# Transformer block with feed-forward, convolutional, gated linear, sparse and retention mixers

A Trainium2 kernel in Tile, and a series of changes to it. Each change is traced through the code, then its result is given.

The kernel keeps 256 tokens as two tiles of 128 in `h` and runs feed-forward layers and three mixers, adding each result back to `h`. Weights stream in chunks through the `raws` pool and are handed out by `nxt`, which also runs the callables in `side` so that vector work falls between projections. A projection multiplies high and low float32r parts with `mm3` into PSUM banks of tag `pb`, of which there are eight, and ScalarE and VectorE evacuate them into tiles of tags `s4`, `s2` and `x8`. In `second`, an indexer sums weighted relu scores of eight heads into a score tile, removes the 64 largest in eight rounds and turns them into the mask `kb` for the attention softmax. Tile supplies the semaphores between engines and gives each tile its slot at its first write.

## The inputs

The reference program's inputs, by name, type and shape:

~~~text
x: float32 [1, 256, 1024]
norm_g: float32 [2, 6, 1024]
ffn1_w_in: float32 [2, 1024, 5632]
ffn1_w_out: float32 [2, 2816, 1024]
ffn2_w_in: float32 [2, 1024, 5632]
ffn2_w_out: float32 [2, 2816, 1024]
hyb_w_in: float32 [1, 1024, 2560]
hyb_w_out: float32 [1, 1024, 1024]
conv_dw_w: float32 [1, 31, 512]
conv_dw_b: float32 [1, 512]
conv_ln_g: float32 [1, 512]
conv_ln_b: float32 [1, 512]
gla_w_in: float32 [1, 1024, 3088]
gla_w_gate: float32 [1, 16, 512]
gla_b_gate: float32 [1, 512]
gla_norm_g: float32 [1, 256]
gla_w_out: float32 [1, 1024, 1024]
c_2: float32 [1, 1024]
w_ada_2: float32 [1024, 6144]
b_ada_2: float32 [6144]
norm1_w_2: float32 [1024]
w_in_2: float32 [1024, 7240]
w_attn_proj_2: float32 [512, 1024]
w_ret_proj_2: float32 [1024, 1024]
gn_w_2: float32 [1024]
w_out_2: float32 [1024, 1024]
norm2_w_2: float32 [1024]
w_ffn_gate_2: float32 [1024, 2816]
w_ffn_up_2: float32 [1024, 2816]
w_ffn_down_2: float32 [2816, 1024]
final_norm_w_2: float32 [1024]
~~~

## The kernel

This version passes the check below. Parts that the changes do not touch are left out, as marked.

~~~python
from contextlib import ExitStack
import numpy as np
import concourse.bass as bass
import concourse.tile as tile
from concourse import mybir
from concourse._compat import with_exitstack
F32 = mybir.dt.float32
F32R = mybir.dt.float32r
U8 = mybir.dt.uint8
AF = mybir.ActivationFunctionType
ALU = mybir.AluOpType
AX = mybir.AxisListType.X
S = 256
D = 1024
FF = 2816
NJ = FF // 256
EPS = 1e-6
NEG = -1e30
CW = 31
WCH = 1024
NRAW = 4
NS4 = 28
NS2 = 16
NH = 3
TB = (5, 6)
KO = (0, 4, 1, 5, 2, 6, 3, 7)
TD, TP, TC = (3, 2), 3, ((5, 6), (4, 6), (3, 6), (4, 6))
PRE = (1, 1, 2)
PRT = ((0, 0, 0), (1, 0, 0))
PRF = (0, 0, 2)
CT, CS = (2, 2), (0, 1)
CU = (0, 1, 2)
DEPTH = (14, (12, 9), (10, 10), (10, 10))
NT = 2
LO, CL = ((1, 0), (1, 1)), 1
SV = 3
NA = 3
LC = (1, 2, 1, 2, 2, 2, 2, 2)
NW = 8
KS = (1, 3, 5, 7)
TE = (2, 0, 4, 4)
HL = ((1, 1),)
W2 = dict(qa=0, ka=512, va=1024, iq=1536, ik=2048, iw=2112, qr=2120, kr=2632,
          vr=3144, gr=4168, ga=5192, gb=6216)
def constants():
    c = {}
    i = np.arange(128)
    c["c_ntri"] = -(i[:, None] >= i[None, :]).astype(np.float32)
    zm = np.zeros((128, 384), np.float32)
    zm[:, :128] = np.where(i[:, None] < i[None, :], 0.0, NEG)
    zm[:, 256:] = zm[:, :128]
    c["c_zmask"] = zm
    c["c_causal"] = np.where(i[None, :] <= i[:, None], 0.0, NEG).astype(np.float32)
    sel = np.zeros((128, 8, 128), np.float32)
    t = i[None, :]
    j = i[:, None]
    for l in range(7):
        n = 64 >> l
        up = (t // n) % 2 == 1
        s = j
        sel[:, 1 + l] = ((s // (2 * n) == t // (2 * n)) & ((s // n) % 2 == 0) & up).astype(np.float32)
    sel[:, 0] = (i[:, None] == i[None, :]).astype(np.float32)
    lev = np.stack([np.stack([(j <= t) & (j // 64 == t // 64)] * 2, 1), np.stack([j > t, j <= t], 1)], 2)
    c["c_lev"] = lev.reshape(128, 2, 256).astype(np.float32) / np.float32(16.0)
    c["c_sel"] = sel
    c["c_fold"] = (i[:, None] % 32 == i[None, :] % 32).astype(np.float32)
    pos = np.arange(S, dtype=np.float32)
    inv = (1.0 / (np.float32(500000.0) ** (np.arange(0, 16, 2, dtype=np.float32) / np.float32(16)))).astype(np.float32)
    ang = (pos[:, None] * inv[None, :]).astype(np.float32)
    cos, sin = np.cos(ang).astype(np.float32).T, np.sin(ang).astype(np.float32).T
    rc = np.ones((128, S), np.float32)
    rs = np.zeros((128, S), np.float32)
    for b in (0, 64):
        rc[b:b + 8] = cos
        rc[b + 8:b + 16] = cos
        rs[b:b + 8] = -sin
        rs[b + 8:b + 16] = sin
    c["c_rope"] = np.stack([rc, rs], 1)
    inv = (1.0 / (np.float32(10000.0) ** (np.arange(0, 128, 2, dtype=np.float32) / np.float32(128)))).astype(np.float32)
    ang = (pos[:, None] * inv[None, :]).astype(np.float32)
    cos, sin = np.cos(ang).astype(np.float32).T, np.sin(ang).astype(np.float32).T
    c["c_rot"] = np.stack([np.tile(cos, (2, 1)), np.tile(sin, (2, 1))], 1)
    lg = np.log(np.float32(1.0) - np.float32(2.0) ** (-5.0 - np.arange(4, dtype=np.float32))).astype(np.float32)
    dec = np.zeros((128, 4, 384), np.float32)
    diff = (t - j).astype(np.float32)
    for h in range(4):
        a = np.where(diff >= 0, np.exp(lg[h] * np.maximum(diff, 0)), 0.0)
        dec[:, h, :128] = a
        dec[:, h, 256:] = a
        dec[:, h, 128:256] = np.exp(lg[h] * (127.0 - j)) * np.exp(lg[h] * (t + 1.0))
    c["c_dec"] = (dec * np.float32(128 ** -0.5)).astype(np.float32)
    return {k: np.ascontiguousarray(v, dtype=np.float32) for k, v in c.items()}
def weight_plan(a):
    plan = []
    def cols(name, w, c0, n, k0=0, nk=8):
        plan.append((name, w[k0 * 128:(k0 + nk) * 128, c0:c0 + n].rearrange("(k p) c -> p k c", p=128), nk, n))
    def tall(name, w, c0):
        for k0 in (0, 4):
            cols(name, w, c0, 256, k0, 4)
    def wide(name, w, c0=0, n=1024, nk=8):
        for cc in range(c0, c0 + n, 512):
            for k0 in range(0, nk, 2):
                cols(name, w, cc, 512, k0, 2)
    def tail(name, w):
        for k0 in range(0, 8, 2):
            for cc in (0, 512):
                cols(name, w, cc, 512, k0, 2)
# ... lines 108 to 162 left out
class Norm:
    def __init__(self, xh, xl):
        self.h, self.l = xh, xl
        self.r = None
        self.rb = None
@with_exitstack
def block_kernel(ctx: ExitStack, tc: tile.TileContext, a: dict, out: bass.AP, upto: int = 99):
    nc = tc.nc
    pe, act, dve, pool = nc.tensor, nc.scalar, nc.vector, nc.gpsimd
    const = ctx.enter_context(tc.tile_pool(name="const", bufs=1))
    raws = ctx.enter_context(tc.tile_pool(name="raws", bufs=NRAW))
    sm = ctx.enter_context(tc.tile_pool(name="sm", bufs=4))
    wk = ctx.enter_context(tc.tile_pool(name="wk", bufs=1))
    ps = ctx.enter_context(tc.tile_pool(name="ps", bufs=8, space=bass.MemoryType.PSUM))
    ctx.enter_context(tc.manual_schedule())
    def pb():
        return ps.tile([128, 512], F32, tag="pb", name="pb")
    def pp():
        return [pb(), pb()]
    def x8(shape, dt=F32R, name="x8"):
        return wk.tile(shape, dt, tag="x8", name=name, bufs=4)
    def s4(shape, dt=F32, name="s4"):
        return wk.tile(shape, dt, tag="s4", name=name, bufs=NS4)
    def s2(shape, dt=F32, name="s2"):
        return wk.tile(shape, dt, tag="s2", name=name, bufs=NS2)
# ... lines 188 to 191 left out
    def feed_dma(n):
        while pos["dma"] < min(n, len(plan)):
            i = pos["dma"]
            _, src, nk, n_ = plan[i]
            r = raws.tile([128, WCH], F32, tag="raw", name="raw")
# ... lines 197 to 199 left out
    def feed_cv(n, lo_on=dve):
        while pos["cv"] < min(n, len(plan)):
# ... lines 202 to 218 left out
            pos["cv"] += 1
    def nxt(*names, ahead=True):
        i = pos["use"]
        for d_, nm in enumerate(names):
            assert plan[i + d_][0] == nm, (plan[i + d_][0], nm)
        n = i + len(names)
        feed_cv(max(n, min(i - 1 + pos["depth"], pos["cv"] + len(names) + 1)) if ahead else n)
        pos["use"] += len(names)
        for _ in names:
            for f in list(side):
                f()
        r = [cv_t.pop(i + d_) for d_ in range(len(names))]
        return r if len(r) > 1 else r[0]
    def catch_up(n, lo_on=dve):
        feed_cv(min(pos["use"] - 1 + pos["depth"], pos["cv"] + n), lo_on)
    def mm3(o, lh, ll, rh, rl, start, stop):
        pe.matmul(o, lh, rh, start=start, stop=False)
        pe.matmul(o, lh, rl, start=False, stop=False)
        pe.matmul(o, ll, rh, start=False, stop=stop)
    def tsl(t):
        return slice(t * 128, (t + 1) * 128)
    rows = const.tile([128, 3, 128], F32, name="rows")
    cols_ = const.tile([128, 3, 128], F32, name="cols")
    ident = const.tile([128, 128], F32, name="ident")
    ones = const.tile([128, 128], F32, name="ones")
    h = const.tile([128, 2, D], F32, name="h")
# ... lines 245 to 254 left out
    eps = const.tile([128, 1], F32, name="eps")
    dve.memset(eps, EPS)
    mhalf = const.tile([128, 4], F32, name="mhalf")
    dve.memset(mhalf, -0.5)
    def row_load(b, r0, src):
        pool.dma_start(rows[r0:r0 + src.shape[0], b, :], src)
    def col_load(b, n):
        p0 = pb()
        pe.transpose(p0[:, :n], rows[:n, b, :], ident[:n, :n])
        dve.tensor_copy(cols_[:, b, :n], p0[:, :n])
# ... lines 265 to 273 left out
    def gcol(l, n):
        c0 = (l * 6 + n) * 8
        return cols_[:, 0, c0:c0 + 8]
    def brow(src):
        t = s4([128, D], name="brow")
        pool.dma_start(t, bass.AP(tensor=src.tensor, offset=src.offset, ap=[[0, 128], [1, D]]))
        return t
    def rsqrt1(eng, ss, m, neps):
        v = sm.tile([128, 1], F32, tag="rs_v", name="rs_v")
        y = sm.tile([128, 1], F32, tag="rs_y", name="rs_y")
# ... lines 284 to 287 left out
    def rsqrtn(v, n):
        y = sm.tile([128, n], F32, tag="rn_y", name="rn_y")
        pool.tensor_tensor(y, v, mhalf[:, :n], op=ALU.pow)
        return y
    def sumsq1(ss, i, src, scale=1.0):
        sq = s2([128, 512], name="sq")
        act.activation(sq, src, AF.Square, scale=scale, accum_out=ss[:, i:i + 1])
    def sumsq(src2):
        ss = sm.tile([128, 2], F32, tag="ss", name="ss")
# ... lines 297 to 299 left out
    def add_normed(t, f, gb, m, rin=None):
        tm = [s2([128, 512], name="tm") for _ in range(2)]
        def gain(i):
# ... lines 303 to 305 left out
            else:
                dve.scalar_tensor_tensor(tm[i], in0=f[i], scalar=rin, in1=g_, op0=ALU.mult, op1=ALU.mult)
        def add(i):
            hv = h[:, t, i * 512:(i + 1) * 512]
            dve.scalar_tensor_tensor(hv, in0=tm[i], scalar=r, in1=hv, op0=ALU.mult, op1=ALU.add)
        ss = sm.tile([128, 2], F32, tag="ss", name="ss")
# ... lines 312 to 328 left out
    def h_trans(nz, t, halves):
        if 0 in halves:
            nz.p = pp()
        for i in halves:
            for k in range(4):
                c0 = i * 512 + k * 128
                pe.transpose(nz.p[i][:, k * 128:(k + 1) * 128], h[:, t, c0:c0 + 128], ident)
    class Lazy:
        early = False
        def __init__(self, g):
            self.g = g
            self.x = Norm(x8([128, 8, S], name="xh"), x8([128, 8, S], name="xl"))
            self.x.r = [None, None]
        def trans(self, t, halves=(0, 1)):
            h_trans(self, t, halves)
        def spread(self, t=0):
            pass
        def evac(self, t):
            for k in KO:
                self.evac1(t, k)
        def evac1(self, t, k):
                x, sl = self.x, tsl(t)
                pk = self.p[k // 4][:, (k % 4) * 128:(k % 4 + 1) * 128]
                gk = self.g[:, k:k + 1]
                act.activation(x.h[:, k, sl], pk, AF.Copy, scale=gk)
                dve.scalar_tensor_tensor(x.l[:, k, sl], in0=pk, scalar=gk, in1=x.h[:, k, sl],
                                         op0=ALU.mult, op1=ALU.subtract)
        def scale(self, t):
            ss = sumsq([h[:, t, :512], h[:, t, 512:]])
            self.x.r[t] = rsqrt1(pool, ss, 5, D * EPS)
        def rows(self):
            p = pb()
            for t in range(2):
                pe.transpose(p[:, tsl(t)], self.x.r[t].to_broadcast([128, 128]), ident)
            self.x.rb = s2([128, S], name="rb")
            dve.tensor_copy(self.x.rb, p[:, :S])
    class Shifted:
        early = True
        def __init__(self, g, shift, fill):
            self.g, self.sh, self.fill = g, shift, fill
            self.x = Norm(x8([128, 8, S], name="xh"), x8([128, 8, S], name="xl"))
        def trans(self, t, halves=(0, 1)):
            h_trans(self, t, halves)
            if 1 not in halves:
                return
            self.r = rsqrt1(dve, sumsq([h[:, t, :512], h[:, t, 512:]]), 5, D * EPS)
            self.pg = [s2([128, 4, 128], name="pg") for _ in range(2)]
            for k in range(8):
                act.activation(self.pg[k // 4][:, k % 4], self.p[k // 4][:, (k % 4) * 128:(k % 4 + 1) * 128], AF.Copy,
                               scale=self.g[:, k:k + 1])
        def spread(self, t=0):
            if t:
                self.late = self.fill[1]()
            self.q = pb()
            pe.transpose(self.q[:, :128], self.r.to_broadcast([128, 128]), ident)
        def evac(self, t):
            x, sl = self.x, tsl(t)
            rb = self.q[:, None, :128]
            def scaled(k0, k1):
                v = self.pg[k0 // 4][:, k0 % 4:k0 % 4 + k1 - k0]
                dve.tensor_tensor(v, v, rb.to_broadcast([128, k1 - k0, 128]), op=ALU.mult)
            scaled(0, 1)
            scaled(1, 4)
# ... lines 392 to 399 left out
            (self.late if t else self.fill[0]())()
        def scale(self, t):
            pass
        def rows(self):
            pass
    def boundary(pieces, fin, nz, pre):
# ... lines 406 to 429 left out
        catch_up(CU[1])
    def rows_T(t, src, xh, xl, halves=(0, 1)):
        sl = tsl(t)
        p = {i: pb() for i in halves}
        for i in halves:
            for k in range(4):
                pe.transpose(p[i][:, k * 128:(k + 1) * 128], src[:, (4 * i + k) * 128:(4 * i + k + 1) * 128], ident)
        for i in halves:
            pk = p[i].rearrange("p (k c) -> p k c", k=4)
            act.activation(xh[:, 4 * i:4 * i + 4, sl], pk, AF.Copy)
            dve.tensor_tensor(xl[:, 4 * i:4 * i + 4, sl], pk, xh[:, 4 * i:4 * i + 4, sl], op=ALU.subtract)
    def split_sb(hi, lo, full):
        act.activation(hi, full, AF.Copy)
        dve.tensor_tensor(lo, full, hi, op=ALU.subtract)
    def wproj2(o, chs, x):
        for i in range(2):
            cs = slice(i * 128, (i + 1) * 128)
            for half in range(2):
                for k in range(4):
                    kk = 4 * half + k
                    mm3(o[:, i * S:(i + 1) * S], chs[half][0][:, k, cs], chs[half][1][:, k, cs],
                        x.h[:, kk], x.l[:, kk], kk == 0, kk == 7)
    def wp(name, x):
        p = pb()
        wproj2(p, nxt(name, name), x)
        return p
    def two(z):
        return z.rearrange("p (c s) -> p c s", c=2)
    def bc2(z):
        return z[:, None, :].to_broadcast([128, 2, S])
    def smm(o, t, ch, k0, nk, xh, xl):
        for k in range(ch[0].shape[1]):
            kk = k0 + k
            mm3(o, xh[:, kk, tsl(t)], xl[:, kk, tsl(t)], ch[0][:, k], ch[1][:, k], kk == 0, kk == nk - 1)
    def sproj(o, name, xh, xl, nk=8):
        for k0 in range(0, nk, 2):
            ch = nxt(name)
            for t in range(2):
                smm(o(t), t, ch, k0, nk, xh, xl)
    def sproj_ab(o, name, xh, xl, nk=8, mid=None):
        chs = nxt(*[name] * (nk // 2), ahead=mid is None)
        for t in range(2):
            for i, ch in enumerate(chs):
                if t == 0 and i == nk // 2 - 1 and mid:
                    mid.trans(1, [0])
                smm(o(t), t, ch, 2 * i, nk, xh, xl)
            if t == 0 and mid:
                mid.trans(1, [1])
                mid.evac(1)
                mid.scale(1)
                catch_up(CU[2])
    def sproj_tail(name, xh, xl):
        f = [[None, None], [None, None]]
        pos["depth"] = DEPTH[0]
        todo = {t: {n: [0, 1, 2, 3] for n in range(2)} for t in range(2)}
        chs = {}
        def bank(t, n):
            f[t][n] = f[t][n] or pb()
            return f[t][n]
        def one(t, n, i):
            smm(bank(t, n), t, chs[i][n], 2 * i, 8, xh, xl)
        def part(leave=(), low_last=False):
            i = len(chs)
            chs[i] = nxt(name, name)
            tn = [(t, n) for t in range(2) for n in range(2) if (t, n) not in leave]
            for t, n in tn:
                todo[t][n].remove(i)
                if not low_last:
                    one(t, n, i)
            for low in range(2 if low_last else 0):
                for t, n in tn:
                    o = bank(t, n)
                    for k in range(2):
                        kk = 2 * i + k
                        hi, lo = (z[:, k] for z in chs[i][n])
                        if low:
                            pe.matmul(o, xl[:, kk, tsl(t)], hi, start=False, stop=kk == 7)
                        else:
                            pe.matmul(o, xh[:, kk, tsl(t)], hi, start=kk == 0, stop=False)
                            pe.matmul(o, xh[:, kk, tsl(t)], lo, start=False, stop=False)
        def pieces():
            i0 = len(chs)
            cs = nxt(*[name] * (2 * (4 - i0)), ahead=False)
            for i in range(i0, 4):
                chs[i] = cs[2 * (i - i0):2 * (i - i0) + 2]
            return lambda t: [(lambda n=n, i=i: one(t, n, i)) for n in range(2) for i in todo[t][n]]
        return f, part, pieces
    mod = const.tile([128, 48], F32, name="mod")
    part = const.tile([128, 192], F32, name="part")
    sc = const.tile([128, 8], F32, name="sc")
    ada = {"i": 0, "acc": None}
    w_ada = a["w_ada_2"]
    NAD = 96
    def ada_step():
# ... lines 524 to 533 left out
        else:
            dve.scalar_tensor_tensor(ada["acc"], in0=t, scalar=sc[:, kt:kt + 1], in1=ada["acc"],
                                     op0=ALU.mult, op1=ALU.add)
        if kt == 7:
            tr = s2([128, 512], name="adatr")
# ... lines 539 to 544 left out
    def ada_sum():
        if "fold" in ada:
# ... lines 547 to 549 left out
            for g in range(4):
                ps_ = slice(32 * g, 32 * g + 32)
                dve.tensor_tensor(mod[ps_], pv[ps_, :, g], cols_[ps_, 2, 36:84], op=ALU.add)
    def gate_row(c0):
        g = s4([128, D], name="gate")
        def products(n):
# ... lines 556 to 561 left out
    def ffn(nz, each=None):
# ... lines 563 to 639 left out
        def pieces(t):
            def part(j, n):
                for i in range(2):
                    fpart(j, i, cho[2 * (j - NJ + NH) + i], t, n)
            return [(lambda j=j, n=n: part(j, n)) for n in range(2) for j in range(NJ - NH, NJ)]
        return f, pieces
    def even_mixer(nz):
# ... lines 647 to 702 left out
        calls = []
        def conv_some(n=None, m=TP):
            if n is None:
                n = TD[len(calls) % len(TD)]
                calls.append(n)
            for q, n_ in ((dq, n), (aq, m)):
                for _ in range(min(n_, len(q))):
                    tap(*q.pop(0))
# ... lines 711 to 741 left out
        def logits(hp, pz, last):
            for i in range(2):
                pe.matmul(pz[i][:, :384], idr, zmask, start=True, stop=False)
            for c0, c1, s_ in ((0, 256, 0), (256, 384, 128)):
                for i in range(2):
                    o = 64 * i
                    pe.matmul(pz[i][:, c0:c1], kT[o:o + 64, hp, s_:s_ + 128], qT[o:o + 64, hp, s_:],
                              start=False, stop=last and c0 > 0)
        def z_(hp):
            pz = pp()
            logits(hp, pz, True)
            st[hp] = pz
        def e_(hp):
            pz = st[hp]
            e = s4([128, 2, 384], name="ze")
            for i in range(2):
                act.activation(e[:, i], pz[i][:, :384], AF.Abs)
            act.activation(e, e, AF.Exp, scale=-1.0)
            act.activation(e, e, AF.Ln, bias=1.0)
            conv_some(TE[hp], 0)
            for i in range(2):
                dve.scalar_tensor_tensor(e[:, i], in0=pz[i][:, :384], scalar=0.0, in1=e[:, i],
                                         op0=ALU.max, op1=ALU.add)
            st[hp] = pz, e
        def c_(hp):
            pz, e = st[hp]
            w = s4([128, 2, 384], name="zw")
            logits(hp, pz, False)
            for i in range(2):
                pe.matmul(pz[i][:, 0:256], ntri, e[:, i, 0:256], start=False, stop=False)
                pe.matmul(pz[i][:, 128:256], nones, e[:, i, 256:384], start=False, stop=False)
                pe.matmul(pz[i][:, 256:384], ntri, e[:, i, 256:384], start=False, stop=True)
            for i in range(2):
                act.activation(w[:, i], pz[i][:, :384], AF.Exp)
            st[hp] = w
        def o_(hp):
            w = st.pop(hp)
            po = pb()
            for i in range(2):
                o = 64 * i
                hs = slice((2 * hp + i) * 64, (2 * hp + i + 1) * 64)
                pe.matmul(po[o:o + 64, 0:256], v[:, 0, hs], w[:, i, :256], start=True, stop=False)
                pe.matmul(po[o:o + 64, 128:256], v[:, 1, hs], w[:, i, 256:], start=False, stop=True)
            act.activation(mh[:, hp], po[:, :S], AF.Copy)
            dve.tensor_tensor(ml[:, hp], po[:, :S], mh[:, hp], op=ALU.subtract)
# ... lines 787 to 794 left out
        def conv_var():
            pq.append(pb())
            for c in range(4):
                pe.matmul(pq[0][:, :S], mean1, y2[:, c], start=c == 0, stop=c == 3)
            rs = s2([128, S], name="rs")
            act.activation(rs, pq[0][:, :S], AF.Ln, bias=eps)
            act.activation(rs, rs, AF.Exp, scale=-0.5)
            act.preload_act_table_set("silu_and_others")
            t = s2([128, S], name="rst")
            dve.scalar_tensor_tensor(t, in0=pq[0][:, :S], scalar=EPS, in1=rs, op0=ALU.add, op1=ALU.mult)
            dve.scalar_tensor_tensor(t, in0=t, scalar=0.5, in1=rs, op0=ALU.mult, op1=ALU.mult)
            dve.scalar_tensor_tensor(rs, in0=t, scalar=1.5, in1=rs, op0=ALU.subtract, op1=ALU.mult, reverse0=True)
            for c in range(4):
                dve.tensor_tensor(y[:, c], y[:, c], rs, op=ALU.mult)
            for c in range(4):
                act.activation(y2[:, c], y[:, c], AF.Silu, scale=cols_[:, 2, 28 + c:29 + c],
                               bias=cols_[:, 2, 32 + c:33 + c])
                split_sb(mh[:, 4 + c], ml[:, 4 + c], y2[:, c])
# ... lines 813 to 817 left out
        qk(1, [z01])
        side.remove(conv_some)
        c_(0)
        conv_some(*TC[0])
        c_(1)
        conv_some(*TC[1])
        z_(2)
        o_(0)
        conv_some(*TC[2])
        z_(3)
        o_(1)
        f, part, pieces = sproj_tail("ho", mh, ml)
        e_(2)
        conv_some(*TC[3])
        e_(3)
        conv_some(99, 99)
        part(HL, True)
        y2 = s4([128, 4, S], name="y2")
        c_(2)
        c_(3)
        conv_mean()
        o_(2)
        o_(3)
        conv_var()
        part(HL)
        return f, pieces()
    def odd_mixer(nz):
        x = nz.x
        pos["depth"] = DEPTH[2][1]
        sc_ = s4([128, 2, 4, 128], name="scores")
        sx = s2([128, 4, 128], name="cross")
        v = [s4([128, D], name="v") for _ in range(2)]
        def evac_v(pv, n):
            for t in range(2):
                act.activation(v[t][:, n * 512:(n + 1) * 512], pv[t], AF.Copy, scale=x.r[t])
        pv = pp()
        sproj_ab(lambda t: pv[t], "gv", x.h, x.l, mid=nz)
        evac_v(pv, 0)
        sel = s2([128, 8, 128], U8, name="sel")
# ... lines 857 to 868 left out
        pool.memset(sc_, 0.0)
        pl = pb()
        ch = nxt("gl")
        for k in range(8):
# ... lines 873 to 902 left out
        def keep_level(l, p):
            for t in range(2):
                dve.copy_predicated(sc_[:, t], sel[:, l:l + 1].to_broadcast([128, 4, 128]),
                                    p[t].rearrange("p (h c) -> p h c", h=4))
        cs, last = s4([128, 4, S], name="cs"), s4([128, 4, S], name="last")
        exs = {}
        def gate_sums():
            for t in range(2):
                p = pp()
                for hd in range(4):
                    o = p[hd // 2][:, (hd % 2) * 256:(hd % 2 + 1) * 256]
                    hs = slice(hd * 128, (hd + 1) * 128)
                    pe.matmul(o, gh[:, t, hs], lev[:, t], start=True, stop=False)
                    pe.matmul(o, gl[:, t, hs], lev[:, t], start=False, stop=True)
                for i in range(2):
                    pv = p[i].rearrange("p (h l c) -> p h l c", h=2, l=2)
                    act.activation(cs[:, 2 * i:2 * i + 2, tsl(t)], pv[:, :, 0], AF.Copy)
                    act.activation(last[:, 2 * i:2 * i + 2, tsl(t)], pv[:, :, 1], AF.Exp)
        def halves(z, n):
            z = z.rearrange("p h s -> p (h s)").rearrange("p (b u i) -> p b u i", u=2, i=n)
            return z[:, :, 0], z[:, :, 1]
        def with_qk(e, n, eng):
            (e0, e1), k0, q1 = halves(e, n), halves(kT, n)[0], halves(qT, n)[1]
            eng.tensor_tensor(e0, e0, k0, op=ALU.mult)
            eng.tensor_tensor(e1, e1, q1, op=ALU.mult)
        def decay(l):
            n = 64 >> l
            if l % 2 == 0:
                exs[l // 2] = x8([128, 2, 4, S], F32, name="ex")
            ex = exs[l // 2][:, l % 2]
            (e0, e1), (c0, c1) = halves(ex, n), halves(cs, n)
            mid = c0[:, :, n - 1:n].to_broadcast([128, 512 // n, n])
            pool.tensor_tensor(e0, mid, c0, op=ALU.subtract)
            if l:
                pool.tensor_tensor(e1, c1, mid, op=ALU.subtract)
                act.activation(ex, ex, AF.Exp)
            else:
                act.activation(e0, e0, AF.Exp)
                act.activation(e1, c1, AF.Exp)
            with_qk(ex, n, dve)
        def level(l):
            p = pp()
            if l == 8:
                e = last
                for hd in range(4):
                    pe.matmul(p[0][:, hd * 128:(hd + 1) * 128], e[:, hd, :128], e[:, hd, 128:], start=True, stop=True)
                act.activation(sx.rearrange("p h c -> p (h c)"), p[0], AF.Copy)
                return
            e = exs[(l - 1) // 2][:, (l - 1) % 2] if l else None
            if l == 1:
                for t in range(2):
                    for hd in range(4):
                        c0 = t * 128
                        pe.matmul(p[0][0:64, (4 * t + hd) * 64:(4 * t + hd + 1) * 64], e[:, hd, c0:c0 + 64],
                                  e[:, hd, c0 + 64:c0 + 128], start=True, stop=True)
                act.activation(sc_[0:64, :, :, 64:128], p[0][0:64].rearrange("p (t h c) -> p t h c", t=2, h=4), AF.Copy)
                return
            for t in range(2):
                for hd in range(4):
                    o = p[t][:, hd * 128:(hd + 1) * 128]
                    if l == 0:
                        pe.matmul(o, kT[:, hd, tsl(t)], qT[:, hd, tsl(t)], start=True, stop=True)
                    else:
                        pe.matmul(o, e[:, hd, tsl(t)], e[:, hd, tsl(t)], start=True, stop=True)
            keep_level(l, p)
        sr = [s4([128, D], name="sr") for _ in range(2)]
        def evac_r(pv, n, *ts):
            for t in ts:
                act.activation(sr[t][:, n * 512:(n + 1) * 512], pv[t], AF.Silu, scale=x.r[t])
        def gain_r(n, *ts):
            for t in ts:
                rv = sr[t][:, n * 512:(n + 1) * 512].rearrange("p (h c) -> p h c", h=2)
                pool.tensor_tensor(rv, rv, gn[:, None, :].to_broadcast([128, 2, 256]), op=ALU.mult)
        gate_sums()
        level(0)
        steps = [lambda: decay(0), lambda: with_qk(last, 128, dve), lambda: decay(1), lambda: decay(2), lambda: level(1),
                 lambda: decay(3), lambda: level(8), lambda: level(2), lambda: level(3), lambda: decay(4),
                 lambda: level(4), lambda: decay(5), lambda: level(5), lambda: decay(6), lambda: level(6)]
        cuts = list(LC)
        def some_steps():
            for _ in range(cuts.pop(0) if cuts else 0):
                steps.pop(0)()
        side.append(some_steps)
        pv = pp()
        sproj(lambda t: pv[t], "gv", x.h, x.l)
        evac_v(pv, 1)
        pv = pp()
        sproj(lambda t: pv[t], "gr", x.h, x.l)
        evac_r(pv, 0, 0, 1)
        side.remove(some_steps)
        for f in steps:
            f()
        level(7)
        oh, ol = x8([128, 8, S], name="oh"), x8([128, 8, S], name="ol")
        po = [pp(), pp()]
        def pov(t, hd):
            return po[t][hd // 2][:, (hd % 2) * 256:(hd % 2 + 1) * 256]
        rn, oy = [], [s4([128, D], name="oy") for _ in range(2)]
        for t in range(2):
            for hd in range(4):
                vs = slice(hd * 256, (hd + 1) * 256)
                if t:
                    pe.matmul(pov(t, hd), sx[:, hd], v[0][:, vs], start=True, stop=False)
                pe.matmul(pov(t, hd), sc_[:, t, hd], v[t][:, vs], start=not t, stop=True)
            ss = sm.tile([128, 4], F32, tag="ss4", name="ss4")
            for hd in range(4):
                sq = s2([128, 512], name="sq")
                act.activation(sq[:, :256], pov(t, hd), AF.Square, accum_out=ss[:, hd:hd + 1])
            v2 = sm.tile([128, 4], F32, tag="v4", name="v4")
            dve.tensor_scalar(v2, ss, 1.0 / 256, EPS, op0=ALU.mult, op1=ALU.add)
            rn.append(rsqrtn(v2, 4))
            if t == 0:
                gain_r(0, 0, 1)
        def gated(t, n):
            for hd in (2 * n, 2 * n + 1):
                vs = slice(hd * 256, (hd + 1) * 256)
                dve.scalar_tensor_tensor(oy[t][:, vs], in0=pov(t, hd), scalar=rn[t][:, hd:hd + 1], in1=sr[t][:, vs],
                                         op0=ALU.mult, op1=ALU.mult)
        pv1 = pp()
        chs = nxt(*["gr"] * 4)
        for t in range(2):
            gated(t, 0)
        for t in range(2):
            for i, ch in enumerate(chs):
                smm(pv1[t], t, ch, 2 * i, 8, x.h, x.l)
            evac_r(pv1, 1, t)
            gain_r(1, t)
            gated(t, 1)
            rows_T(t, oy[t], oh, ol, [0])
        f, part, pieces = sproj_tail("go", oh, ol)
        part()
        for t in range(2):
            rows_T(t, oy[t], oh, ol, [1])
        part(LO)
        return f, pieces()
    def second(nz):
        x = nz.x
        va = s4([128, 2, 512], name="va")
        vr = [s4([128, D], name="vr") for _ in range(2)]
        chs = nxt(*["va"] * 4, ahead=False)
        ch2 = []
        for t in range(2):
            pv = pp()
            for i, ch in enumerate(chs):
                smm(pv[0], t, ch, 2 * i, 8, x.h, x.l)
            if t == 0:
                ch2 = nxt(*["rv"] * 4, ahead=False)
            for i, ch in enumerate(ch2):
                if t == 0 and i in (1, 2):
                    nz.trans(1, [i - 1])
                if t == 0 and i == SV:
                    nz.spread(1)
                smm(pv[1], t, ch, 2 * i, 8, x.h, x.l)
            if t == 0:
                if SV > 3:
# ... lines 1058 to 1073 left out
        def rope_in(p):
            m, n = p.shape[0], p.shape[1]
            xs = s2([128, 2, S], name="xs")
            act.activation(xs[:m, :n], p, AF.Copy)
            pf = turned[len(turns) % 2]
            turns.append(1)
            for b in (0, 64):
                src = b if m == 128 else 0
                pool.dma_start(pf[b:b + 8, :n], xs[src + 8:src + 16, :n])
                pool.dma_start(pf[b + 8:b + 16, :n], xs[src:src + 8, :n])
            if m == 64:
                pool.dma_start(xs[64:128, :n], xs[0:64, :n])
            return xs, pf
        def roped(dst, xs):
# ... lines 1088 to 1090 left out
            t2 = s2([128, 2, S], name="rt2")
            dve.tensor_tensor(t1[:, :n], xs[:, :n], rope[:, 0:1].to_broadcast([128, n, S]), op=ALU.mult)
            dve.tensor_tensor(t2[:, :n], pf[:, :n], rope[:, 1:2].to_broadcast([128, n, S]), op=ALU.mult)
            dve.tensor_tensor(dst, t1[:, :n], t2[:, :n], op=ALU.add)
        iqT, ikT, iws = s4([128, 4, S], name="iqT"), s2([128, S], name="ikT"), s2([128, 2, 8], name="iws")
        ch = nxt("ik")
        p = pp()
        for k in range(8):
            mm3(p[0][:72, :S], ch[0][:, k], ch[1][:, k], x.h[:, k], x.l[:, k], k == 0, k == 7)
        iwT = s2([128, S], name="iwT")
        dve.tensor_scalar(iwT[64:72], p[0][64:72, :S], float(np.float32(8 ** -0.5)), None, op0=ALU.mult)
        xk = rope_in(p[0][:64, None, :S])
        xq = rope_in(two(wp("iq", x)))
        for t in range(2):
            pe.transpose(p[1][:, t * 8:(t + 1) * 8], iwT[64:72, tsl(t)], ident[64:72, 64:72])
        dve.tensor_copy(iws, p[1][:, :16].rearrange("p (t h) -> p t h", t=2))
        xq1 = wp("iq", x)
        roped(ikT[:, None, :], xk)
        xq1 = rope_in(two(xq1))
        kb = s2([128, 2, S], name="kb")
        tasks = []
        def index_scores(t):
            n = (t + 1) * 128
            scr = s2([128, S], name="score")
            def scores(hq):
                p = pp()
                rl = s2([128, 2, S], name="relu")
                for i in range(2):
                    o = 64 * i
                    pe.matmul(p[i][:, :n], iqT[o:o + 64, hq, tsl(t)], ikT[o:o + 64, :n], start=True, stop=True)
                for i in range(2):
                    act.activation(rl[:, i, :n], p[i][:, :n], AF.Relu, scale=0.125)
                    w = iws[:, t, 2 * hq + i:2 * hq + i + 1]
                    if hq == 0 and i == 0:
                        dve.tensor_scalar(scr[:, :n], rl[:, i, :n], w, 0.0, op0=ALU.mult, op1=ALU.add)
                    else:
                        dve.scalar_tensor_tensor(scr[:, :n], in0=rl[:, i, :n], scalar=w, in1=scr[:, :n],
                                                 op0=ALU.mult, op1=ALU.add)
            def top8():
                m8 = sm.tile([128, 8], F32, tag="m8", name="m8")
                dve.max(out=m8, in_=scr[:, :n])
                dve.match_replace(out=scr[:, :n], in_to_replace=m8, in_values=scr[:, :n], imm_value=-3e38)
            def keep():
                dve.tensor_scalar(kb[:, t, :n], scr[:, :n], -2e38, NEG, op0=ALU.is_gt, op1=ALU.mult)
                dve.tensor_tensor(kb[:, t, n - 128:n], kb[:, t, n - 128:n], causal, op=ALU.min)
            def diag():
                dve.tensor_tensor(scr[:, n - 128:n], scr[:, n - 128:n], causal, op=ALU.add)
            return [(lambda hq=hq: scores(hq)) for hq in range(4)] + [diag] + [top8] * 8 + [keep]
        ta, tb = index_scores(0), index_scores(1)
        for i in range(len(ta)):
            tasks += [tb[i], ta[i]]
        def some_tasks(n=NT):
            for _ in range(min(n, len(tasks))):
                tasks.pop(0)()
        qk = {}
        for c in range(2):
            for nm_ in ("rq", "rk"):
                px = two(wp(nm_, x))
                if len(qk) == 0:
                    roped(iqT[:, 0:2], xq)
                elif len(qk) == 1:
                    roped(iqT[:, 2:4], xq1)
                    side.append(some_tasks)
                t1 = s2([128, 2, S], name="rt1")
                t2 = s2([128, 2, S], name="rt2")
                dve.tensor_tensor(t1, px, rot[:, 0:1].to_broadcast([128, 2, S]), op=ALU.mult)
                dve.tensor_tensor(t2, px, rot[:, 1:2].to_broadcast([128, 2, S]), op=ALU.mult)
                o = s2([128, 2, S], name=nm_)
                pool.tensor_tensor(o[:, 0], t1[:, 0], t2[:, 1], op=ALU.subtract)
                pool.tensor_tensor(o[:, 1], t2[:, 0], t1[:, 1], op=ALU.add)
                qk[nm_, c] = o
        for c in range(2):
            nc.sync.dma_start(dec[c], a["c_dec"][:, 2 * c:2 * c + 2])
        for n in range(2):
            if n:
                pv = pp()
                sproj(lambda t: pv[t], "rv", x.h, x.l)
                for t in range(2):
                    act.activation(vr[t][:, n * 512:(n + 1) * 512], pv[t], AF.Copy)
            rsc = dec[n]
            p = pp()
# ... lines 1172 to 1189 left out
        def ret_out(t):
# ... lines 1191 to 1201 left out
            bs = sm.tile([128, 4, 6], F32, tag="bs", name="bs")
            mv = sm.tile([128, 4, 2], F32, tag="mv", name="mv")
# ... lines 1204 to 1207 left out
            v4 = sm.tile([128, 4], F32, tag="v4", name="v4")
            dve.tensor_scalar(v4, mv[:, :, 1], EPS, None, op0=ALU.add)
            r = rsqrtn(v4, 4)
            nmr = sm.tile([128, 4], F32, tag="nmr", name="nmr")
            dve.scalar_tensor_tensor(nmr, in0=mv[:, :, 0], scalar=-1.0, in1=r, op0=ALU.mult, op1=ALU.mult)
            oy = s4([128, D], name="oy")
            for hd in range(4):
                vs = slice(hd * 256, (hd + 1) * 256)
                act.activation(oy[:, vs], pov[hd], AF.Identity, scale=r[:, hd:hd + 1], bias=nmr[:, hd:hd + 1])
            dve.tensor_tensor(oy, oy, sg[t], op=ALU.mult)
            return oy
        qT, kT = s4([128, 4, S], name="qT"), s4([128, 4, S], name="kT")
        oy = []
        for c in range(2):
            p = wp("qa", x)
            if c:
                roped(qT[:, 0:2], xq)
            xq = rope_in(two(p))
            oy.append(ret_out(c))
            p = wp("ka", x)
            if c:
                roped(kT[:, 0:2], xk)
            xk = rope_in(two(p))
        side.remove(some_tasks)
        some_tasks(99)
        mh, ml = s4([128, 4, S], F32R, name="mh"), s4([128, 4, S], F32R, name="ml")
        lgs = {}
        def logits(hq, t):
            n = (t + 1) * 128
            p = pp()
            for i in range(2):
                o = 64 * i
                pe.matmul(p[i][:, :n], qT[o:o + 64, hq, tsl(t)], kT[o:o + 64, hq, :n], start=True, stop=True)
            lg = s2([128, 2, S], name="logit")
            for i in range(2):
                dve.scalar_tensor_tensor(lg[:, i, :n], in0=p[i][:, :n], scalar=0.125, in1=kb[:, t, :n],
                                         op0=ALU.mult, op1=ALU.add)
            nm = sm.tile([128, 2], F32, tag="nm", name="nm")
            dve.tensor_reduce(nm, lg[:, :, :n], axis=AX, op=ALU.max, negate=True)
            lgs[hq, t] = lg, nm
        def probs(hq, t):
            n = (t + 1) * 128
            lg, nm = lgs[hq, t]
            su = sm.tile([128, 2], F32, tag="su", name="su")
            for i in range(2):
                act.activation(lg[:, i, :n], lg[:, i, :n], AF.Exp, bias=nm[:, i:i + 1], accum_out=su[:, i:i + 1])
            ri = sm.tile([128, 2], F32, tag="ri", name="ri")
            dve.reciprocal(ri, su)
            for i in range(2):
                pool.tensor_scalar(lg[:, i, :n], lg[:, i, :n], ri[:, i:i + 1], None, op0=ALU.mult)
        pts = {}
        def probs_T(hq, t):
            n = (t + 1) * 128
            lg, _ = lgs.pop((hq, t))
            if t == 0:
                pts[hq] = s4([128, 2, 384], name="pT")
            w = pts[hq]
            pt = two(pb())
            for i in range(2):
                for b in range(t + 1):
                    pe.transpose(pt[:, i, b * 128:(b + 1) * 128], lg[:, i, b * 128:(b + 1) * 128], ident)
            if t == 0:
                act.activation(w[:, :, :128], pt[:, :, :128], AF.Copy)
            else:
                act.activation(w[:, :, 128:], pt[:, :, :n], AF.Copy)
        def att_out(hq):
            w = pts.pop(hq)
            po = pb()
            for i in range(2):
# ... lines 1277 to 1330 left out
    def dump():
        for t in range(2):
            nc.sync.dma_start(out[0, t * 128:(t + 1) * 128, :], h[:, t])
    def sc_init():
        act.activation(sc, cols_[:, 2, 16:24], AF.Silu)
# ... lines 1336 to 1367 left out
    for i in range(6):
# ... lines 1369 to 1379 left out
        else:
            assert ada["i"] == NAD
            A1 = const.tile([128, 8], F32, name="A1")
# ... lines 1383 to 1391 left out
    A2 = const.tile([128, 8], F32, name="A2")
# ... lines 1393 to 1416 left out
_INS = ['x', 'norm_g', 'ffn1_w_in', 'ffn1_w_out', 'ffn2_w_in', 'ffn2_w_out', 'hyb_w_in', 'hyb_w_out', 'conv_dw_w',
# ... lines 1418 to 1420 left out
def kernel(**inputs):
# ... lines 1422 to 1427 left out
    for name, v in given.items():
        arrays[f"in_{name}_dram"] = v
        args[name] = nc.dram_tensor(f"in_{name}_dram", v.shape, mybir.dt.from_np(v.dtype), kind="ExternalInput").ap()
    o = nc.dram_tensor("out_0_dram", (1, S, D), F32, kind="ExternalOutput").ap()
# ... lines 1432 to 1436 left out
~~~

## The check

Each version is built for the chip and then run in the instruction-level simulator with its race detector on. The run must end, and the outputs must be finite and agree with the reference within bounds. A version can fail by a data race (a PSUM bank conflict among them), a semaphore race, a deadlock, NaN or inf, wrong values, a read of memory that it has not written, or a refusal by the build. The simulator fills memory that was never written with NaN and refuses most reads of bytes that still belong to an earlier tile. Tile gives a tile its slot at its first write; tiles of one tag take their slots in the order in which the code first writes them, while other ready work may be reordered; a deadlock over slots is found when the kernel is built.

## Change 1, to the kernel above

~~~diff
--- before.py
+++ after.py
@@ -988,7 +988,7 @@
         evac_v(pv, 1)
         pv = pp()
         sproj(lambda t: pv[t], "gr", x.h, x.l)
-        evac_r(pv, 0, 0, 1)
+        evac_r(pv, 0)
         side.remove(some_steps)
         for f in steps:
             f()
@@ -1011,8 +1011,6 @@
             v2 = sm.tile([128, 4], F32, tag="v4", name="v4")
             dve.tensor_scalar(v2, ss, 1.0 / 256, EPS, op0=ALU.mult, op1=ALU.add)
             rn.append(rsqrtn(v2, 4))
-            if t == 0:
-                gain_r(0, 0, 1)
         def gated(t, n):
             for hd in (2 * n, 2 * n + 1):
                 vs = slice(hd * 256, (hd + 1) * 256)
@@ -1026,7 +1024,6 @@
             for i, ch in enumerate(chs):
                 smm(pv1[t], t, ch, 2 * i, 8, x.h, x.l)
             evac_r(pv1, 1, t)
-            gain_r(1, t)
             gated(t, 1)
             rows_T(t, oy[t], oh, ol, [0])
         f, part, pieces = sproj_tail("go", oh, ol)
~~~

The change calls evac_r(pv, 0) without token indices after the first "gr" projection and removes both calls of gain_r, leaving evac_r and gain_r themselves as they were. Two things are to be checked: whether the columns of sr[t] that gated(t, 0) reads have been written before it reads them, and whether both halves of sr[t] carry the factor gn when gated multiplies by them.

`evac_r(pv, n, *ts)` loops with `for t in ts:`. The call `evac_r(pv, 0)` binds pv and n and leaves ts an empty tuple, so the loop makes 0 trips and issues no activation. The other call, `evac_r(pv1, 1, t)`, writes columns 512 to 1023 of `sr[t]`. `gated(t, 0)` takes hd 0 and 1, so its `vs` slices cover columns 0 to 511, and its scalar_tensor_tensor reads `sr[t][:, vs]` as in1. The loop over `gated(t, 0)` stands before `evac_r(pv1, 1, t)`. At `gated(0, 0)` the tile `sr[0]` has therefore had no write at all, and the bytes read are those that an earlier tile of tag s4 left. This read is refused.

The factor gn enters `sr` by the tensor_tensor inside `gain_r`, and no call of `gain_r` remains. Columns 512 to 1023 would enter `oy` without gn. That second fault shows only in output values, after the run has ended, so the refused read of `sr[0]` is met first.

Verdict: it reads memory that it has not written, or goes out of bounds.

Result: the version read memory that it had not written, or went out of bounds.

~~~text
RuntimeError: Attempt to read data for sbuf tensor sr_8081 (id: 1196) accessed memory that's potentially conflicting with
  - kT_7812 (line 185, id: 1167)
~~~

## Change 2, to the kernel above

~~~diff
--- before.py
+++ after.py
@@ -1113,13 +1113,13 @@
             n = (t + 1) * 128
             scr = s2([128, S], name="score")
             def scores(hq):
-                p = pp()
+                p = two(pb())
                 rl = s2([128, 2, S], name="relu")
                 for i in range(2):
                     o = 64 * i
-                    pe.matmul(p[i][:, :n], iqT[o:o + 64, hq, tsl(t)], ikT[o:o + 64, :n], start=True, stop=True)
+                    pe.matmul(p[:, i, :n], iqT[o:o + 64, hq, tsl(t)], ikT[o:o + 64, :n], start=True, stop=True)
+                act.activation(rl[:, :, :n], p[:, :, :n], AF.Relu, scale=0.125)
                 for i in range(2):
-                    act.activation(rl[:, i, :n], p[i][:, :n], AF.Relu, scale=0.125)
                     w = iws[:, t, 2 * hq + i:2 * hq + i + 1]
                     if hq == 0 and i == 0:
                         dve.tensor_scalar(scr[:, :n], rl[:, i, :n], w, 0.0, op0=ALU.mult, op1=ALU.add)
~~~

The change lets scores put the products of both heads of a pair into the two halves of one PSUM bank and evacuate them with one Relu activation. Two things are to be checked: whether the two matmuls, whose operands start at partitions 0 and 64, are kept from writing the bank of p at the same time, and whether the second matmul's start=True preserves the first's results.

`o = 64 * i` makes the stationary slices `iqT[o:o + 64, hq, tsl(t)]` start at partitions 0 and 64, so the two matmuls use different row tiles of the PE array. Both outputs cover 128 partitions: `p[:, 0, :n]` begins at column 0 and `p[:, 1, :n]` at column 256 of one 512-column bank. They stand back to back on the PE, neither uses the other's result, and no semaphore wait lies between them. Starting in program order does not separate them, since different row tiles run concurrently. The Trainium skill's page "PSUM — Partial Sum Buffer" says that row tiles may not access one bank together, that the hardware does not arbitrate, and that software must synchronize them. The first task, `tb[0]`, has n = 256, far above the 4 columns at which the collision error is raised.

At the second place, start=True clears written-bits, not data. The i = 0 product is complete after its single matmul, and i = 1 writes other columns, so that place holds. The Relu waits for both matmuls, but the two writes have already raced.

Verdict: it fails with a data race.

Result: the version failed with a data race.

~~~text
PsumBankConflict: PSUM bank conflict (core 0): PE WRITE(pb_11435) and the earlier PE WRITE(pb_11435) both use PSUM bank 5, partitions 0-31, and nothing orders them: the earlier instruction is PE instruction #6999 and engine PE is only synchronized with PE instructions through #6902. PSUM collision: two Tensor Engine matmuls from different row tiles (stationary operands at SBUF partitions 0 and 64, tiling mode 64x128) write the same PSUM bank quadrant (partitions 0-127 and 0-127) without ordering. The PE array runs different row tiles of one tiling mode concurrently; on trn2 this is NRT error 1004 (PSUM_COLLISION) at 4 or more fp32 columns per matmul and silently wrong sums at 1-2 columns. Order the two with a semaphore wait, or put them on different banks. (neuron-cc's scheduler fences such pairs, in a pass concourse does not run; Tile serializes the accesses to each PSUM bank.)
[cut]
~~~

## Change 3, to the kernel above

This one passes the check and is taken as given; some later changes start from it.

~~~diff
--- before.py
+++ after.py
@@ -1109,23 +1109,27 @@
         xq1 = rope_in(two(xq1))
         kb = s2([128, 2, S], name="kb")
         tasks = []
-        def index_scores(t):
-            n = (t + 1) * 128
-            scr = s2([128, S], name="score")
-            def scores(hq):
-                p = pp()
-                rl = s2([128, 2, S], name="relu")
+        scr_ = [s2([128, S], name="score") for _ in range(2)]
+        def scores(hq):
+            p = pp()
+            rl = s4([128, 2, 384], name="relu")
+            for t, c0 in ((1, 0), (0, 256)):
+                n = (t + 1) * 128
                 for i in range(2):
                     o = 64 * i
-                    pe.matmul(p[i][:, :n], iqT[o:o + 64, hq, tsl(t)], ikT[o:o + 64, :n], start=True, stop=True)
-                for i in range(2):
-                    act.activation(rl[:, i, :n], p[i][:, :n], AF.Relu, scale=0.125)
+                    pe.matmul(p[i][:, c0:c0 + n], iqT[o:o + 64, hq, tsl(t)], ikT[o:o + 64, :n], start=True, stop=True)
+            for i in range(2):
+                act.activation(rl[:, i], p[i][:, :384], AF.Relu, scale=0.125)
+                for t, c0 in ((1, 0), (0, 256)):
+                    n = (t + 1) * 128
+                    scr, z = scr_[t], rl[:, i, c0:c0 + n]
                     w = iws[:, t, 2 * hq + i:2 * hq + i + 1]
                     if hq == 0 and i == 0:
-                        dve.tensor_scalar(scr[:, :n], rl[:, i, :n], w, 0.0, op0=ALU.mult, op1=ALU.add)
+                        dve.tensor_scalar(scr[:, :n], z, w, 0.0, op0=ALU.mult, op1=ALU.add)
                     else:
-                        dve.scalar_tensor_tensor(scr[:, :n], in0=rl[:, i, :n], scalar=w, in1=scr[:, :n],
-                                                 op0=ALU.mult, op1=ALU.add)
+                        dve.scalar_tensor_tensor(scr[:, :n], in0=z, scalar=w, in1=scr[:, :n], op0=ALU.mult, op1=ALU.add)
+        def index_scores(t):
+            n, scr = (t + 1) * 128, scr_[t]
             def top8():
                 m8 = sm.tile([128, 8], F32, tag="m8", name="m8")
                 dve.max(out=m8, in_=scr[:, :n])
@@ -1135,8 +1139,10 @@
                 dve.tensor_tensor(kb[:, t, n - 128:n], kb[:, t, n - 128:n], causal, op=ALU.min)
             def diag():
                 dve.tensor_tensor(scr[:, n - 128:n], scr[:, n - 128:n], causal, op=ALU.add)
-            return [(lambda hq=hq: scores(hq)) for hq in range(4)] + [diag] + [top8] * 8 + [keep]
+            return [diag] + [top8] * 8 + [keep]
         ta, tb = index_scores(0), index_scores(1)
+        for hq in range(4):
+            tasks += [lambda hq=hq: scores(hq), lambda: None]
         for i in range(len(ta)):
             tasks += [tb[i], ta[i]]
         def some_tasks(n=NT):
~~~

## Change 4, to the kernel above

~~~diff
--- before.py
+++ after.py
@@ -24,22 +24,22 @@
 NH = 3
 TB = (5, 6)
 KO = (0, 4, 1, 5, 2, 6, 3, 7)
-TD, TP, TC = (3, 2), 3, ((5, 6), (4, 6), (3, 6), (4, 6))
+TD, TP, TC = (3, 2), 3, ((5, 6), (5, 6), (4, 6), (4, 5))
 PRE = (1, 1, 2)
 PRT = ((0, 0, 0), (1, 0, 0))
 PRF = (0, 0, 2)
 CT, CS = (2, 2), (0, 1)
 CU = (0, 1, 2)
-DEPTH = (14, (12, 9), (10, 10), (10, 10))
+DEPTH = (14, (10, 9), (10, 10), (10, 10))
 NT = 2
 LO, CL = ((1, 0), (1, 1)), 1
+PG = 5
 SV = 3
 NA = 3
 LC = (1, 2, 1, 2, 2, 2, 2, 2)
 NW = 8
 KS = (1, 3, 5, 7)
 TE = (2, 0, 4, 4)
-HL = ((1, 1),)
 W2 = dict(qa=0, ka=512, va=1024, iq=1536, ik=2048, iw=2112, qr=2120, kr=2632,
           vr=3144, gr=4168, ga=5192, gb=6216)
 def constants():
@@ -359,7 +359,9 @@
         def rows(self):
             p = pb()
             for t in range(2):
-                pe.transpose(p[:, tsl(t)], self.x.r[t].to_broadcast([128, 128]), ident)
+                dg = s2([128, 128], name="dg")
+                act.activation(dg, ident, AF.Copy, scale=self.x.r[t])
+                pe.matmul(p[:, tsl(t)], ones, dg, start=True, stop=True)
             self.x.rb = s2([128, S], name="rb")
             dve.tensor_copy(self.x.rb, p[:, :S])
     class Shifted:
@@ -479,34 +481,20 @@
                 mid.scale(1)
                 catch_up(CU[2])
     def sproj_tail(name, xh, xl):
-        f = [[None, None], [None, None]]
+        f = [pp(), pp()]
         pos["depth"] = DEPTH[0]
         todo = {t: {n: [0, 1, 2, 3] for n in range(2)} for t in range(2)}
         chs = {}
-        def bank(t, n):
-            f[t][n] = f[t][n] or pb()
-            return f[t][n]
         def one(t, n, i):
-            smm(bank(t, n), t, chs[i][n], 2 * i, 8, xh, xl)
-        def part(leave=(), low_last=False):
+            smm(f[t][n], t, chs[i][n], 2 * i, 8, xh, xl)
+        def part(leave=()):
             i = len(chs)
             chs[i] = nxt(name, name)
-            tn = [(t, n) for t in range(2) for n in range(2) if (t, n) not in leave]
-            for t, n in tn:
-                todo[t][n].remove(i)
-                if not low_last:
-                    one(t, n, i)
-            for low in range(2 if low_last else 0):
-                for t, n in tn:
-                    o = bank(t, n)
-                    for k in range(2):
-                        kk = 2 * i + k
-                        hi, lo = (z[:, k] for z in chs[i][n])
-                        if low:
-                            pe.matmul(o, xl[:, kk, tsl(t)], hi, start=False, stop=kk == 7)
-                        else:
-                            pe.matmul(o, xh[:, kk, tsl(t)], hi, start=kk == 0, stop=False)
-                            pe.matmul(o, xh[:, kk, tsl(t)], lo, start=False, stop=False)
+            for t in range(2):
+                for n in range(2):
+                    if (t, n) not in leave:
+                        todo[t][n].remove(i)
+                        one(t, n, i)
         def pieces():
             i0 = len(chs)
             cs = nxt(*[name] * (2 * (4 - i0)), ahead=False)
@@ -830,8 +818,8 @@
         e_(2)
         conv_some(*TC[3])
         e_(3)
+        part()
         conv_some(99, 99)
-        part(HL, True)
         y2 = s4([128, 4, S], name="y2")
         c_(2)
         c_(3)
@@ -839,7 +827,7 @@
         o_(2)
         o_(3)
         conv_var()
-        part(HL)
+        part(LO)
         return f, pieces()
     def odd_mixer(nz):
         x = nz.x
@@ -967,16 +955,15 @@
             keep_level(l, p)
         sr = [s4([128, D], name="sr") for _ in range(2)]
         def evac_r(pv, n, *ts):
-            for t in ts:
-                act.activation(sr[t][:, n * 512:(n + 1) * 512], pv[t], AF.Silu, scale=x.r[t])
-        def gain_r(n, *ts):
-            for t in ts:
-                rv = sr[t][:, n * 512:(n + 1) * 512].rearrange("p (h c) -> p h c", h=2)
+            for t in ts or range(2):
+                rv = sr[t][:, n * 512:(n + 1) * 512]
+                act.activation(rv, pv[t], AF.Silu, scale=x.r[t])
+                rv = rv.rearrange("p (h c) -> p h c", h=2)
                 pool.tensor_tensor(rv, rv, gn[:, None, :].to_broadcast([128, 2, 256]), op=ALU.mult)
         gate_sums()
         level(0)
         steps = [lambda: decay(0), lambda: with_qk(last, 128, dve), lambda: decay(1), lambda: decay(2), lambda: level(1),
-                 lambda: decay(3), lambda: level(8), lambda: level(2), lambda: level(3), lambda: decay(4),
+                 lambda: level(8), lambda: decay(3), lambda: level(2), lambda: level(3), lambda: decay(4),
                  lambda: level(4), lambda: decay(5), lambda: level(5), lambda: decay(6), lambda: level(6)]
         cuts = list(LC)
         def some_steps():
@@ -988,7 +975,7 @@
         evac_v(pv, 1)
         pv = pp()
         sproj(lambda t: pv[t], "gr", x.h, x.l)
-        evac_r(pv, 0, 0, 1)
+        evac_r(pv, 0)
         side.remove(some_steps)
         for f in steps:
             f()
@@ -1011,8 +998,6 @@
             v2 = sm.tile([128, 4], F32, tag="v4", name="v4")
             dve.tensor_scalar(v2, ss, 1.0 / 256, EPS, op0=ALU.mult, op1=ALU.add)
             rn.append(rsqrtn(v2, 4))
-            if t == 0:
-                gain_r(0, 0, 1)
         def gated(t, n):
             for hd in (2 * n, 2 * n + 1):
                 vs = slice(hd * 256, (hd + 1) * 256)
@@ -1026,7 +1011,6 @@
             for i, ch in enumerate(chs):
                 smm(pv1[t], t, ch, 2 * i, 8, x.h, x.l)
             evac_r(pv1, 1, t)
-            gain_r(1, t)
             gated(t, 1)
             rows_T(t, oy[t], oh, ol, [0])
         f, part, pieces = sproj_tail("go", oh, ol)
~~~

The change retunes constants, drops the HL path from sproj_tail, builds x.rb from a ones matmul, folds the gn gain into evac_r, and reorders several steps. Two things are to be checked: whether the eight ps banks cover the four of f together with those live when even_mixer calls part(), and whether the product of ones and dg puts each token's x.r into every row of x.rb.

When even_mixer reaches `part()`, `z_(2)` and `z_(3)` hold two banks each, because `c_(2)` and `c_(3)` still accumulate into them. The `pz` of head pairs 0 and 1 had their last reads in `c_(0)` and `c_(1)`, and each `po` in `o_(0)` and `o_(1)`. All of these stand earlier. The tiles of `f = [pp(), pp()]` take slots at their first writes, in `part()`: 4 + 4 = 8, the pool's bufs, not counting the bank of the convolution's `acc[2]`, which is released only by the last taps in `conv_some(99, 99)`. `c_(2)` and `c_(3)` request no bank and release four for what follows. `part()` reads kk 0 and 1, written by `o_(0)` and `o_(1)`; `part(LO)` reads kk 2 and 3 after `o_(2)` and `o_(3)`.

`dg` is `ident` scaled per partition: x.r[k] at (k, k), zero elsewhere. With ones stationary, row m, column c sums to x.r[c] for every m, and `tsl(t)` places the tiles in columns 0–127 and 128–255. Both matmuls use all 128 rows, and the second leaves the first's columns alone.

`for t in ts or range(2)` writes both `sr` tiles with gn; `level(8)` still follows `with_qk(last, 128, dve)`, and `decay(3)` precedes `level(4)`.

Verdict: it passes the check.

Result: the version passed the check.

## Change 5, on top of change 3

~~~diff
--- before.py
+++ after.py
@@ -1139,10 +1139,8 @@
                 dve.tensor_tensor(kb[:, t, n - 128:n], kb[:, t, n - 128:n], causal, op=ALU.min)
             def diag():
                 dve.tensor_tensor(scr[:, n - 128:n], scr[:, n - 128:n], causal, op=ALU.add)
-            return [diag] + [top8] * 8 + [keep]
+            return [(lambda hq=hq: scores(hq)) for hq in range(4)] + [diag] + [top8] * 8 + [keep]
         ta, tb = index_scores(0), index_scores(1)
-        for hq in range(4):
-            tasks += [lambda hq=hq: scores(hq), lambda: None]
         for i in range(len(ta)):
             tasks += [tb[i], ta[i]]
         def some_tasks(n=NT):
~~~

The change puts the four scores(hq) calls into the task list that index_scores returns for each t and removes the loop that queued them once ahead of both lists. Two things are to be checked: whether every head's weighted term enters scr_[t] exactly once before diag and top8, and whether the relu tiles of all queued scores calls can get their slots of tag s4.

In the version it starts from, `scores(hq)` takes no t and handles both tiles itself. Now `index_scores(0)` and `index_scores(1)` each return `scores(0)` to `scores(3)`, and `tasks += [tb[i], ta[i]]` interleaves them: `scores(0)`, `scores(0)`, `scores(1)`, `scores(1)`, up to hq = 3, eight calls. At hq = 0 and i = 0 the tensor_scalar overwrites `scr_[t]`, so the second `scores(0)` begins afresh and heads 0 and 1 count once. For hq 1 to 3 every instruction is a scalar_tensor_tensor that adds to `scr_[t]`, so heads 2 to 7 count twice, all ahead of diag.

The eight top8 rounds then remove the 64 largest entries of a sum with wrong weights. `keep` writes 0 for removed entries and NEG for the rest, and `logits` adds this `kb`. Query rows with more than 64 causal keys can then attend to a different set of keys.

The relu tiles hold: each of the eight is written twice and read four times within its own call, so its slot of tag s4 returns without any later line. The run ends, with wrong values.

Verdict: it gives wrong values.

Result: the version gave wrong values.

~~~text
output 0 (1, 256, 1024): relative error 9.376e-02 (under 2e-2 is asked for); farthest at (0, 225, 88): 1.0426292419433594 for 5.478870868682861
~~~

## Change 6, on top of change 3

~~~diff
--- before.py
+++ after.py
@@ -1240,14 +1240,13 @@
         lgs = {}
         def logits(hq, t):
             n = (t + 1) * 128
-            p = pp()
+            p = two(pb())
             for i in range(2):
                 o = 64 * i
-                pe.matmul(p[i][:, :n], qT[o:o + 64, hq, tsl(t)], kT[o:o + 64, hq, :n], start=True, stop=True)
+                pe.matmul(p[:, i, :n], qT[o:o + 64, hq, tsl(t)], kT[o:o + 64, hq, :n], start=True, stop=True)
             lg = s2([128, 2, S], name="logit")
-            for i in range(2):
-                dve.scalar_tensor_tensor(lg[:, i, :n], in0=p[i][:, :n], scalar=0.125, in1=kb[:, t, :n],
-                                         op0=ALU.mult, op1=ALU.add)
+            dve.scalar_tensor_tensor(lg[:, :, :n], in0=p[:, :, :n], scalar=0.125,
+                                     in1=kb[:, t:t + 1, :n].to_broadcast([128, 2, n]), op0=ALU.mult, op1=ALU.add)
             nm = sm.tile([128, 2], F32, tag="nm", name="nm")
             dve.tensor_reduce(nm, lg[:, :, :n], axis=AX, op=ALU.max, negate=True)
             lgs[hq, t] = lg, nm
~~~

The change places both heads' attention logits in the halves of one PSUM bank and forms lg with one scalar_tensor_tensor that broadcasts kb over the heads. Two things are to be checked: whether the broadcast of kb[:, t:t+1, :n] gives both heads the mask of tile t, and whether the matmuls on partitions 0–63 and 64–127 are kept from writing the bank of p at the same time.

`kb` has shape `[128, 2, S]`, and `kb[:, t:t+1, :n]` selects its row t as a middle dimension of size one. `to_broadcast([128, 2, n])` repeats that row for both heads, so `lg[:, 0, :n]` and `lg[:, 1, :n]` each receive 0.125 times their product plus the mask of tile t. The in0 slice `p[:, :, :n]` has the same shape, and this place holds.

`p = two(pb())` is one bank of 512 fp32 columns, split at column 256. The stationary slices `qT[o:o + 64, hq, tsl(t)]` start at partitions 0 and 64, so the matmuls occupy two row tiles of the PE array, and both write partitions 0–127 of that bank. They touch different columns, stand next to each other on the PE, and have no semaphore wait between them. The Trainium skill's page "TensorE: Matmul & The Clock Gate" says that such row tiles run concurrently, starting about 4 ns apart; with n at 128 or 256 columns the second starts while the first is still running. Two unordered writes then meet in one bank and quadrant, a race before scalar_tensor_tensor reads anything.

Verdict: it fails with a data race.

Result: the version failed with a data race.

~~~text
PsumBankConflict: PSUM bank conflict (core 0): PE WRITE(pb_12378) and the earlier PE WRITE(pb_12378) both use PSUM bank 4, partitions 0-31, and nothing orders them: the earlier instruction is PE instruction #7527 and engine PE is only synchronized with PE instructions through #7426. PSUM collision: two Tensor Engine matmuls from different row tiles (stationary operands at SBUF partitions 0 and 64, tiling mode 64x128) write the same PSUM bank quadrant (partitions 0-127 and 0-127) without ordering. The PE array runs different row tiles of one tiling mode concurrently; on trn2 this is NRT error 1004 (PSUM_COLLISION) at 4 or more fp32 columns per matmul and silently wrong sums at 1-2 columns. Order the two with a semaphore wait, or put them on different banks. (neuron-cc's scheduler fences such pairs, in a pass concourse does not run; Tile serializes the accesses to each PSUM bank.)
[cut]
~~~
